# A change to a kernel

A Trainium2 kernel in raw Bass. Each change is traced through the code before it is run; then its result is given, and at the end why.

## The inputs

From the reference program:

~~~python
D_MODEL = 1024
BATCH = 1
SEQ = 256
DEPTH = 2
N_MIXERS = 2
HEAD_DIM = 64
N_HEADS = D_MODEL // HEAD_DIM
N_RWKV = (DEPTH + 1) // 2
N_MOBA = DEPTH // 2
DECAY_LORA = max(32, int(round(1.8 * D_MODEL ** 0.5 / 32)) * 32)
AAA_LORA = max(32, int(round(1.8 * D_MODEL ** 0.5 / 32)) * 32)
GATE_LORA = max(32, int(round(0.6 * D_MODEL ** 0.8 / 32)) * 32)
GN_EPS = HEAD_DIM * 1e-5
MOBA_BLOCK = 256
MOBA_TOPK = 3
Q_CHUNK = 128
ROPE_THETA = 10000.0
D_FF = -(-8 * D_MODEL // (3 * 256)) * 256
ALPHA = (2 * DEPTH) ** 0.25
BETA = (8 * DEPTH) ** -0.25
LN_EPS = 1e-5
DEPTH_2 = 1
N_MEM = 256
D_MIX = D_MODEL
ML_HEADS = 4
ML_DH = D_MIX // 2 // ML_HEADS
ML_W = ML_HEADS * ML_DH
ML_CHUNK = 64
CONV_W = 4
FX_HEADS = 8
FX_DH = (D_MIX - ML_W) // FX_HEADS
FX_W = FX_HEADS * FX_DH
Q_BLOCK = 128
X_HEADS = 4
X_DH = D_MODEL // X_HEADS
D_FF_2 = 4 * D_MODEL
EPS = 1e-6
IN_SIZES = (2 * ML_W, ML_W, ML_W, ML_HEADS, ML_HEADS, FX_W, FX_W, FX_W, FX_HEADS)
def setup_inputs(seed=0):
    out = dict(first_inputs(seed))
    for name, value in second_inputs(seed + 1).items():
        if name != "x":
            out[name + "_2"] = value
    return out
def setup_inputs(seed=0):
    import zlib
    import numpy as np
    out = dict(_drawn_inputs(seed))
    spreads = {}
    factors = {'rwkv_w1': 7.351,
     'rwkv_w2': 7.217,
     'rwkv_a0': 5.047,
     'rwkv_k_k': 7.266,
     'rwkv_k_a': 4.284,
     'rwkv_gn_g': 4.895,
     'rwkv_gn_b': 7.794,
     'ml_conv_b_2': 8.0,
     'ml_b_i_2': 64.0,
     'ml_b_f_2': 31.176,
     'fx_b_f_2': 26.648,
     'ln_x_2': 5.053,
     'ln_mem_2': 3.577}
    for name, (base, spread) in spreads.items():
        noise = np.random.default_rng([zlib.crc32(name.encode()), seed]).standard_normal(out[name].shape)
        drawn = base * np.exp(spread * noise) if base else spread * noise
        out[name] = __import__('jax').numpy.asarray(drawn.astype(out[name].dtype))
    for name, factor in factors.items():
        out[name] = (out[name] * factor).astype(out[name].dtype)
    return out
~~~

## The kernel

This version passes the check below. Parts that the changes do not touch are left out, as marked.

~~~python
from contextlib import ExitStack
import numpy as np
import concourse.bass as bass
from concourse import mybir
F32 = mybir.dt.float32
F32R = mybir.dt.float32r
ALU = mybir.AluOpType
ACT = mybir.ActivationFunctionType
AX_X = mybir.AxisListType.X
P = 128
T = 256
TT = T // P
C = 1024
KT = C // P
HD = 64
NEG = -1.0e30
SLAB = 2048
RAW = 3
WS = 3
# ... lines 20 to 29 left out
HB = 64
NL = 6
# ... lines 32 to 72 left out
    def tall(src, layer, n):
        return [("tall", src, layer, 2 * i, 0) for i in range(n)]
# ... lines 75 to 120 left out
    at, out = 0, {}
# ... lines 122 to 126 left out
def over(ap, n):
    return ap.unsqueeze(1).broadcast_to([ap.shape[0], n, ap.shape[1]])
def along(ap, n):
    return ap.unsqueeze(2).broadcast_to([ap.shape[0], ap.shape[1], n])
def build(nc, d, out, upto=99):
    plan, first = weight_plan()
    n_slabs = len(plan)
    with ExitStack() as ctx:
        def sb(name, shape, dt=F32, where=None):
            return (where or ctx).enter_context(nc.sbuf_tensor(name, shape, dt))
        def sem(name):
            return ctx.enter_context(nc.semaphore(name))
        ps = ctx.enter_context(nc.psum_tensor("ps", [P, 8, 512], F32))
        w_raw = sb("w_raw", [P, RAW, SLAB])
        w_hi = sb("w_hi", [P, WS, SLAB], F32R)
        w_lo = sb("w_lo", [P, WS, SLAB], F32R)
        x_tm = sb("x_tm", [P, TT, C])
        mix_hi = sb("mix_hi", [P, KT, T], F32R)
        mix_lo = sb("mix_lo", [P, KT, T], F32R)
# ... lines 146 to 154 left out
        eps_c = sb("eps_c", [P, 3])
# ... lines 156 to 160 left out
        with ExitStack() as a_rw:
            ar = sb("ar", [P, KT, TT, 2, P], where=a_rw)
            k_fm, r_fm = (ar[:, :, :, n, :].rearrange("p a t c -> p (a t) c") for n in range(2))
            rk_sel = sb("rk_sel", [P, KT, 2], where=a_rw)
            v_tm = sb("v_tm", [P, TT, C], where=a_rw)
# ... lines 166 to 180 left out
            with ExitStack() as a:
# ... lines 182 to 188 left out
                gn_g = sb("gn_g", [P, 256], where=a)
                gn_b = sb("gn_b", [P, 256], where=a)
                sw, av, kk, cum, cprev, e_pos, e_neg, kmod, norm_k, b_ta, k_ta = (
# ... lines 192 to 197 left out
                u_m = sb("u_m", [P, 256], where=a)
                sa_m = sb("sa_m", [P, TT, 256], where=a)
                state = sb("state", [P, 2, HD], where=a)
# ... lines 201 to 209 stand in the diff
            at, m = cols_r[name]
            return rw_c[:, at + lo:at + (n or m)]
        a_m = ctx.enter_context(ExitStack())
# ... lines 213 to 245 left out
            bias = sb("bias", [P, 4, 3 * P], where=a)
# ... lines 247 to 262 left out
        hi_done, lo_done, slab_done = sem("hi_done"), sem("lo_done"), sem("slab_done")
        dve_step, act_step, pool_step = sem("dve_step"), sem("act_step"), sem("pool_step")
        consts_loaded, par_loaded, x_loaded, xt_loaded = (
            sem("consts_loaded"), sem("par_loaded"), sem("x_loaded"), [sem("xt_loaded0"), sem("xt_loaded1")])
# ... lines 267 to 269 left out
        def wait_slab(eng, i, r=0, per=0):
            eng.wait_ge(lo_done, i + 1 + r * per)
        def wview(w, i, kind):
            v = w[:, i % WS, :]
            return v.rearrange("p (k n) -> p k n", k=8 if kind == "wide" else 2)
        pe_step = sem("pe_step")
        HEADS = [0, 2, 1, 3]
        mixed_ready = sem("mixed_ready")
        mix_hi_done, mix_lo_done = sem("mix_hi_done"), sem("mix_lo_done")
        lora1_mm, lora1_out = sem("lora1_mm"), sem("lora1_out")
        proj_taken = sem("proj_taken")
        chain_ready, chain_taken = sem("chain_ready"), sem("chain_taken")
        side_ready, side_act, side_dve = sem("side_ready"), sem("side_act"), sem("side_dve")
        kk2_ready, rkr_ready, cum_ready, exp_done, prep_ready = (
            sem(n) for n in ("kk2_ready", "rkr_ready", "cum_ready", "exp_done", "prep_ready"))
        inv_ready = [sem(f"inv_ready{t}") for t in range(TT)]
# ... lines 286 to 303 stand in the diff
        def side_steps(g, slot):
            steps = [(g + 1 if k in PREP else g - 2 if k == S_YT else g - 1 if k == S_G else g, k) for k in SIDE_SLOTS[slot]]
            return [(n, k) for n, k in steps if 0 <= n < 4]
        def v_bank(i):
# ... lines 308 to 314 stand in the diff
        def wait_side(eng, n):
            by_dve = side_order[n][1] in BY_DVE
            count = sum((k in BY_DVE) == by_dve for _, k in side_order[:n + 1])
            eng.wait_ge(side_dve if by_dve else side_act, count)
        INV = 1 + SLOTS
        INVR = SLOTS
        MIXES = [("r", 0), ("k", 2), ("w", 1), ("a", 4), ("v", 3), ("g", 5)]
        stat_ready, sd_ready, xn_ready, tr_ready, xfm_ready, xhi_ready, xlo_ready, xtm_ready = (
            sem(n) for n in ("stat_ready", "sd_ready", "xn_ready", "tr_ready", "xfm_ready", "xhi_ready",
                             "xlo_ready", "xtm_ready"))
        gain_loaded = sem("gain_loaded")
        ffn_act, ffn_taken, hid_hi_done, hid_ready = (
            sem(n) for n in ("ffn_act", "ffn_taken", "hid_hi_done", "hid_ready"))
        p_taken = sem("p_taken")
# ... lines 329 to 338 left out
        bank_done = sem("bank_done")
        rstd_ready, xn0_ready, xn_act, xn_dve = sem("rstd_ready"), sem("xn0_ready"), sem("xn_act"), sem("xn_dve")
        mem_loaded, final_ready = sem("mem_loaded"), sem("final_ready")
        NORMS = [
# ... lines 343 to 350 left out
        def ffn_slabs(name, j):
            s0, n = FFN[name][:2]
            w = 1 if name == "ff2" else 2
            at = s0 + (w + 1) * j - (1 if j else 0)
# ... lines 355 to 359 left out
        O_MOBA, O_FX, O_X = 0, 4, 8
        O_ML = 4
        CAUSAL = [(0, 0, P), (1, P, 3 * P)]
# ... lines 363 to 368 stand in the diff
            count = [0]
            def link(ins):
                count[0] += 1
                ins.then_inc(s, 1)
                eng.wait_ge(s, count[0])
# ... lines 374 to 376 left out
        def _(sp):
            def load_wa(g):
                for dst, src in ((w2, d["w2"]), (a2, d["a2"])):
                    sp.dma_start(dst[:, :], src[:, 256 * g:256 * g + 256]).then_inc(lora2_loaded, 16)
            def load_g(g):
# ... lines 382 to 389 stand in the diff
            def load(i, r=0, per=0):
                if i >= RAW:
                    wait_slab(sp, i - RAW, r, per)
                src = d["weights"][i + r * per] if per else d["weights"][i]
# ... lines 394 to 400 stand in the diff
                    sp.wait_ge(mix_lo_done, 4)
                    load_wa(0)
                    load_g(0)
                if i == 16:
                    for g in range(1, 4):
                        sp.wait_ge(side_ready, side_at(g - 1, S_A) + 1)
# ... lines 407 to 417 stand in the diff
                    load(i, r, 6)
            for i in range(18 + 6 * rounds, n_slabs):
                load(i)
        @block.scalar
        def _(act):
            link = chain(act, act_step)
            def hi(i, r=0, per=0):
                if i >= n_slabs:
                    return
                act.wait_ge(raw_loaded[i % RAW], 16 * (i // RAW + 1) + r * (16 * per // RAW))
                if i >= WS:
                    act.wait_ge(slab_done, i - WS + 1 + r * per)
                nc.scalar.copy(w_hi[:, i % WS, :], w_raw[:, i % RAW, :]).then_inc(hi_done, 1)
# ... lines 431 to 489 left out
            def exponentials(g):
# ... lines 491 to 495 left out
                nc.scalar.activation(sdec[:, g, :], sdec[:, g, :], ACT.Exp, scale=-DECAY).then_inc(exp_done, 1)
            def side_step(g, k):
                z = side(g, k)
                if k in (S_W, S_A):
                    name, dst = (("rwkv_w0", sw), ("rwkv_a0", av))[k == S_A]
                    for m in range(2):
                        ins = nc.scalar.activation(dst[:, 2 * m:2 * m + 2, :], z[:, T * m:T * m + T].rearrange(
                            "p (t c) -> p t c", t=2), ACT.Sigmoid, bias=pcol(name, 2 * g + m))
                elif k == S_KK:
                    ins = nc.scalar.activation(norm_k[:, :, :], z.rearrange("p (a b) -> p a b", a=4), ACT.Sqrt)
                elif k == S_BON:
                    ins = nc.scalar.copy(bon[:, g, :], z[:, 0:8])
                elif k == S_BK:
                    ins = nc.scalar.copy(bk_tm[:, g % 2, :, :, :].rearrange("p a b c -> p (a b c)"), z)
# ... lines 510 to 522 stand in the diff
                low, high = slice(0, HB), slice(HB, P)
                if k in (C_U0, C_U1):
                    ins = nc.scalar.copy(u_m[low, :], z[low, 0:256])
                elif k in (C_V0, C_V1):
                    ins = nc.scalar.copy(u_m[high, :], z[high, 0:256])
                elif k in (C_SA0, C_SA1):
                    ins = nc.scalar.copy(sa_m[low, k == C_SA1, :], z[low, 0:256])
                elif k in (C_SB0, C_SB1):
                    ins = nc.scalar.copy(sa_m[high, k == C_SB1, :], z[high, 0:256])
                elif k == C_ST:
                    for m in range(2):
# ... lines 534 to 544 stand in the diff
            side_step(0, S_A)
            side_step(0, S_KK)
# ... lines 547 to 552 left out
            for g in range(4):
# ... lines 554 to 556 left out
                for slot in range(SLOTS):
                    for n, k in chain_steps(g, slot):
                        chain_step(n, k)
                    for n, k in side_steps(g, slot):
                        if k not in BY_DVE:
                            side_step(n, k)
                    if slot == 2 and g < 3:
# ... lines 564 to 578 stand in the diff
                name, g_at, b_at, e, mean = NORMS[q]
                for t in range(TT):
# ... lines 581 to 584 left out
                    if mean:
                        nc.scalar.activation(sd[:, t:t + 1], mv[:, t, 1:2], ACT.Sqrt, bias=eps_c[:, e:e + 1]).then_inc(sd_ready, 1)
                    else:
                        link(nc.scalar.activation(xn[:, t, :], src[:, t, :], ACT.Square, accum_out=square[:, t:t + 1]))
                        nc.scalar.activation(sd[:, t:t + 1], square[:, t:t + 1], ACT.Sqrt, scale=1.0 / C,
                                             bias=eps_c[:, e:e + 1]).then_inc(sd_ready, 1)
# ... lines 591 to 593 left out
                    at = slice(0, 512) if t else slice(0, C)
# ... lines 595 to 600 left out
            def feature_major(q, i):
                name, g_at, b_at, e, mean = NORMS[q]
                act.wait_ge(tr_ready, 4 * FM_NORMS.index(q) + i + 1)
                for m in range(2):
                    k = 2 * i + m
                    z = ps[:, 4 + i, T * m:T * m + T]
                    if b_at:
                        ins = nc.scalar.activation(x_fm[:, k, :], z, ACT.Identity, scale=pcol(g_at[0], g_at[1] + k),
                                                   bias=pcol(b_at[0], b_at[1] + k))
# ... lines 610 to 612 left out
            def high_part(q, i):
                if i in (1, 2):
                    act.wait_ge(xfm_ready, 2 * FM_NORMS.index(q) + i)
                nc.scalar.copy(x_hi[:, 2 * i:2 * i + 2, :], x_fm[:, 2 * i:2 * i + 2, :]).then_inc(xhi_ready, 1)
# ... lines 617 to 623 left out
            def load_gain(which, layer, q):
                if q:
# ... lines 626 to 632 stand in the diff
            def ffn(name):
                s0, n, h0, per, rounds = FFN[name]
                slabs = per * (2 if name == "ff2" else 3)
                def step(j, r=0):
                    up, down = ffn_slabs(name, j)
                    if j < n:
                        act.wait_ge(slab_done, up[0] + 1 + r * slabs)
# ... lines 640 to 805 left out
        def _(pool):
            plink = chain(pool, pool_step)
            def operands(g):
# ... lines 809 to 824 left out
                tt(r_fm[:, k4, :], r_fm[:, k4, :], e_pos[:, :, :], ALU.mult).then_inc(prep_ready, 1)
            def outputs(g):
                at = slice(256 * g, 256 * g + 256)
                tt = nc.gpsimd.tensor_tensor
                pool.wait_ge(ymean_ready, g + 1)
                plink(tt(y_sb[:, :, :], y_sb[:, :, :], along(ymean[:, :], HD), ALU.subtract))
                tt(y_sq[:, :, :], y_sb[:, :, :], y_sb[:, :, :], ALU.mult).then_inc(ysq_ready, 1)
                pool.wait_ge(yvar_ready, g + 1)
                v8 = v_tm[:, :, at].rearrange("p t (h c) -> p t h c", c=HD)
                for t in range(TT):
                    tt(y_sq[:, 4 * t:4 * t + 4, :], v8[:, t], along(bon[:, g, 4 * t:4 * t + 4], HD), ALU.mult)
# ... lines 836 to 842 stand in the diff
                wait_side(pool, side_at(g, S_G))
                tt(flat(y_sb), flat(y_sb), g_sb[:, :, :], ALU.mult).then_inc(y_ready, 1)
            operands(0)
            for g in range(4):
                if g < 3:
                    operands(g + 1)
                if g:
# ... lines 850 to 860 stand in the diff
                plink(nc.gpsimd.tensor_tensor(x_tm[:, t, :], xn[:, t, :], gain[:, 0, :], ALU.mult))
                nc.gpsimd.tensor_tensor(x_tm[:, t, :], x_tm[:, t, :], gain[:, 1, :], ALU.add).then_inc(xtm_ready, 1)
# ... lines 863 to 866 left out
        def _(dve):
# ... lines 868 to 872 left out
            def lo(i, r=0, per=0):
                if i >= n_slabs:
                    return
                dve.wait_ge(hi_done, i + 1 + r * per)
                V.tensor_tensor(w_lo[:, i % WS, :], w_raw[:, i % RAW, :], w_hi[:, i % WS, :].bitcast(F32),
                                ALU.subtract).then_inc(lo_done, 1)
# ... lines 879 to 935 left out
            def modified_k(g):
                wait_side(dve, side_at(g, S_A))
                dve.wait_ge(side_ready, side_at(g, S_KK) + 1)
                for m in range(2):
                    at = slice(2 * m, 2 * m + 2)
# ... lines 941 to 943 left out
                V.scalar_tensor_tensor(kmod[:, :, :], kmod[:, :, :], 1.0, k_fm[:, 4 * g:4 * g + 4, :],
                                       ALU.add, ALU.mult).then_inc(kmod_ready, 1)
            def normalized_k(g, m):
                at = slice(2 * m, 2 * m + 2)
                wait_side(dve, side_at(g, S_KK))
                link(V.tensor_scalar(norm_k[:, at, :], norm_k[:, at, :], 1e-12, None, ALU.max))
                link(V.reciprocal(norm_k[:, at, :], norm_k[:, at, :]))
                V.tensor_tensor(kk[:, at, :], kk[:, at, :], norm_k[:, at, :], ALU.mult).then_inc(kk_ready, 1)
            def a_tilde(g):
                dve.wait_ge(exp_done, g + 1)
                dve.wait_ge(kk_ready, 2 * g + 2)
                dve.wait_ge(kmod_ready, g + 1)
# ... lines 956 to 962 stand in the diff
                dve.wait_ge(ysq_ready, g + 1)
                V.tensor_reduce(yvar[:, :], y_sq[:, :, :], AX_X, ALU.add).then_inc(yvar_ready, 1)
# ... lines 965 to 991 stand in the diff
                dve.wait_ge(side_ready, n + 1)
                V.tensor_tensor(dd[:, :, 0, :, :], ps[:, side_bank(n), :].rearrange("p (t h c) -> p t h c", t=TT, h=4),
                                rc("level0").unsqueeze(1).unsqueeze(1).broadcast_to([P, TT, 4, HB]), ALU.mult).then_inc(side_dve, 1)
                wait_side(dve, side_at(g, S_NT))
                link(V.tensor_tensor(dd[:, :, 1, :, :], nt_m[:, :, :, :],
                                     rc("level0T").unsqueeze(1).unsqueeze(1).broadcast_to([P, TT, 4, HB]), ALU.mult))
                for t in range(TT):
                    eight = dd[:, t, :, :, :].rearrange("p d h c -> p (d h) c")
                    V.tensor_tensor(eight, eight, over(rc("ident_h"), 8), ALU.add).then_inc(inv_taken[t], 1)
            def take_pair(g, k):
                t, n = int(k in (S_BA1, S_KA1)), side_at(g, k)
                for q in range(2):
                    dve.wait_ge(side_ready, n + q + 1)
                    z = ps[:, side_bank(n + q), :].rearrange("p (h s c) -> p h s c", h=2, s=2)
                    at = slice(2 * q, 2 * q + 2)
# ... lines 1007 to 1033 left out
            for g in range(4):
                take_scores(g)
                for slot in range(SLOTS):
# ... lines 1037 to 1051 left out
                    if g:
                        if slot == 5:
                            y_mean(g - 1)
                        elif slot == 6:
# ... lines 1056 to 1066 stand in the diff
                if t and n:
                    dve.wait_ge(slab_done, last_slab + 1)
                else:
                    dve.wait_ge(bank_done, 3 * (product - 1) + 2 * t + n + 1)
                at = src[:, t, 512 * n:512 * n + 512]
                return V.scalar_tensor_tensor(at, at, scale, ps[:, base + 2 * t + n, :], ALU.mult, ALU.add)
            def norm_tokens(q, src, scale=None, last_slab=None, product=None):
                name, g_at, b_at, e, mean = NORMS[q]
                def add(t, n):
# ... lines 1076 to 1399 left out
        def _(pe):
            def three(out, hi_l, lo_l, hi_r, lo_r, start, stop):
                nc.tensor.matmul(out, hi_l, hi_r, start=start, stop=False)
                nc.tensor.matmul(out, hi_l, lo_r, start=False, stop=False)
                return nc.tensor.matmul(out, lo_l, hi_r, start=False, stop=stop)
# ... lines 1405 to 1424 left out
            def tall_half(i, hi_x, lo_x, start, stop, t, base=0, r=0, per=0, signal=False):
                if t == 0:
                    wait_slab(pe, i, r, per)
                wh, wl = wview(w_hi, i, "tall"), wview(w_lo, i, "tall")
                for n in range(2):
                    for k in range(2):
                        f, c = slice(P * t, P * t + P), slice(512 * n, 512 * n + 512)
                        last = three(ps[:, base + 2 * t + n, :], hi_x[:, k, f], lo_x[:, k, f], wh[:, k, c], wl[:, k, c],
                                     start and k == 0, stop and k == 1)
                    if t and n:
                        last.then_inc(slab_done, 1)
                    elif signal:
                        last.then_inc(bank_done, 1)
            def tall(i, hi_x, lo_x, start, stop, base=0, r=0, per=0):
                for t in range(TT):
                    tall_half(i, hi_x, lo_x, start, stop, t, base, r, per, signal=stop)
# ... lines 1441 to 1461 left out
            def chain_bank(g, k):
                n = chain_at(g, k)
                if n >= 2:
                    pe.wait_ge(chain_taken, n - 1)
                return ps[:, n % 2, :]
            def free_side(n):
# ... lines 1468 to 1475 stand in the diff
                return slice(HB * h, HB * h + HB)
            def side_step(g, k):
                n = side_at(g, k)
                z = free_side(n)
                b_t, k_t = b_tm[g % 2], k_tm[g % 2]
                if k in (S_W, S_A):
                    pe.wait_ge(lora2_loaded, 32 * (g + 1))
                    w, src = ((w2, tanh_w), (a2, lora_a))[k == S_A]
                    for m in range(2):
                        last = mm(z[:, T * m:T * m + T], w[:, P * m:P * m + P], src[:, :], start=True, stop=True)
                elif k == S_KK:
                    pe.wait_ge(kk2_ready, g + 1)
                    last = mm(z, rc("headones"), kmod[:, :, :].rearrange("p a b -> p (a b)"), start=True, stop=True)
                elif k == S_BON:
                    pe.wait_ge(rkr_ready, g + 1)
                    for t in range(TT):
                        for m in range(2):
                            last = mm(z[:, 4 * t + 2 * m:4 * t + 2 * m + 2], sw[:, 2 * m + t, :], rk_sel[:, 2 * g + m, :],
                                      start=True, stop=True)
                elif k == S_BK:
                    pe.wait_ge(prep_ready, g + 1)
                    for s, src in ((0, b_t), (1, k_t)):
# ... lines 1498 to 1504 stand in the diff
                elif k in PAIRS:
                    t, src = int(k in (S_BA1, S_KA1)), b_t if k in (S_BA0, S_BA1) else k_t
                    both = (z, free_side(n + 1))
                    for m in range(2):
                        for q in range(2):
                            f = slice(HD * q, HD * q + HD)
                            last = mm(both[q][:, T * m:T * m + T], src[f, 2 * m + t, :],
                                      ar[f, 2 * g + m, t, :, :].rearrange("p s c -> p (s c)"), start=True, stop=True)
# ... lines 1513 to 1522 stand in the diff
                n = side_at(g, S_AB)
                ab, nt = free_side(n), free_side(n + 1)
                b_t = b_tm[g % 2]
                for phase in range(2):
                    for t in range(TT):
                        for m in range(2):
                            for hf in range(2):
                                for z, q in ((ab, phase), (nt, 1 - phase)):
                                    f, s = slice(HD * q, HD * q + HD), 2 * q + m
                                    at = slice(256 * t + HB * s, 256 * t + HB * s + HB)
# ... lines 1533 to 1541 left out
            def chain_step(g, k):
                z = chain_bank(g, k)
                dd, rb_g, akrk_g, off_g = dd_m[g % 2], rb_m[g % 2], akrk_m[g % 2], off_m[g % 2]
                v = lambda t, h: v_tm[:, t, 256 * g + HD * h:256 * g + HD * h + HD]
                t = int(k in (C_U1, C_SA1, C_V1, C_SB1))
                if k in (C_U0, C_U1):
                    if t:
# ... lines 1549 to 1560 stand in the diff
                    pe.wait_ge(inv_taken[t], INV * (g + 1))
                    for s, h in enumerate(HEADS):
# ... lines 1563 to 1578 stand in the diff
                                  start=False, stop=s == 3)
                elif k == C_ST:
                    pe.wait_ge(chain_taken, chain_at(g, k))
                    for h in range(4):
                        q, m = head(h)
                        o = z[q, HD * m:HD * m + HD]
# ... lines 1585 to 1601 stand in the diff
                wide_tm(i, rx_hi, rx_lo, v_bank(i))
                if i == 8:
# ... lines 1604 to 1611 left out
            for g in range(4):
                pe.wait_ge(a_ready, g + 1)
                pe.wait_ge(prep_ready, g + 1)
# ... lines 1615 to 1617 left out
                for slot in range(SLOTS):
                    n, dd = slot // 2 + 1, dd_m[g % 2]
                    links = chain_steps(g, slot)
                    for t in range(TT):
                        pe.wait_ge(inv_taken[t], INV * g + 1 + slot)
# ... lines 1623 to 1669 stand in the diff
                    if t:
                        pe.wait_ge(xn_act, n + 1)
# ... lines 1672 to 1895 left out
    for i, (kind, src, layer, r0, c0) in enumerate(plan):
# ... lines 1897 to 1923 left out
    for which, names in CONST_SETS.items():
# ... lines 1925 to 1937 left out
~~~

## The check

Each version is built for the chip and then run in the instruction-level simulator with its race detector on. The run must end, and the outputs must be finite and agree with the reference within bounds. A version can fail by a data race, a semaphore race, a deadlock, NaN or inf, wrong values, a read of memory that it has not written, or a refusal by the build. The simulator fills memory that was never written with NaN and refuses most reads of bytes that still belong to an earlier tile. The race detector takes semaphore waits and drains, with what follows from them, as order. Queue order serves between TensorE's matmuls and transposes, except in the row-tile case below; on another engine it does not order a compute instruction's write after an earlier compute instruction's read, whatever the distance. It also counts as data races, when nothing orders them, two engines on one PSUM bank and 32-partition quadrant, reads included; two matmuls from different row tiles of one tiling mode into one bank and quadrant; and two Pool instructions in which different Q7 cores both read or both write the same 16 partitions, the cores being counted from each operand's start partition. A wait on an engine's compute instruction covers its earlier compute instructions. Most reads of SBUF or PSUM bytes last written under another tensor's name are refused, padding included.

## Change 1, to the kernel above

~~~diff
--- before.py
+++ after.py
@@ -201,9 +201,12 @@
                 smid = sb("smid", [P, 4], where=a)
                 sdec = sb("sdec", [P, 4, 2], where=a)
                 bon = sb("bon", [P, 4, TT * 4], where=a)
-                ymean, yvar, ysd, yrs = (sb(n, [P, TT * 4], where=a) for n in ("ymean", "yvar", "ysd", "yrs"))
+                ymean, yvar, ysd, yrs, last_mean, last_var, last_sd, last_rs = (sb(n, [P, TT * 4], where=a) for n in (
+                    "ymean", "yvar", "ysd", "yrs", "last_mean", "last_var", "last_sd", "last_rs"))
             g_sb, y_sq, y_fm, y_sb = (w_raw[:, RAW - 1, 512 * n:512 * n + 512].rearrange("p (a b) -> p a b", a=m)
                                 for n, m in ((0, TT), (1, TT * 4), (2, 2), (3, TT * 4)))
+            y_last, y_last_sq = (z[:, :, :].rearrange("p a (b c) -> p (a b) c", c=HD) for z in (norm_k, cum))
+            g_last = kmod[:, :, :].rearrange("p (t a) c -> p t (a c)", t=TT)
             b_tm, k_tm, rb_m = (b_ta, b_tb), (k_ta, k_tb), (rb_a, rb_b)
             akrk_m = (x_tm[:, :, :].rearrange("p t (h s c) -> p t h s c", h=4, s=2), akrk_b)
         def rc(name, lo=0, n=None):
@@ -286,18 +289,20 @@
         inv_taken = [sem(f"inv_taken{t}") for t in range(TT)]
         yvar_ready, ysd_ready, y_ready, rwkv_lo_done = (
             sem(n) for n in ("yvar_ready", "ysd_ready", "y_ready", "rwkv_lo_done"))
-        bonus_ready = sem("bonus_ready")
+        bonus_ready, gn_loaded = sem("bonus_ready"), sem("gn_loaded")
         gate_lora_loaded, cprev_ready, kmod_ready, kk_ready, a_ready, ymean_ready, ysq_ready, yrs_ready = (
             sem(n) for n in ("gate_lora_loaded", "cprev_ready", "kmod_ready", "kk_ready", "a_ready", "ymean_ready",
                              "ysq_ready", "yrs_ready"))
-        (C_U0, C_SA0, C_V0, C_SB0, C_ST, C_U1, C_SA1, C_V1, C_SB1, C_Y) = CHAIN = range(10)
-        chain_at = lambda g, k: len(CHAIN) * g + k
-        (S_W, S_A, S_KK, S_BON, S_BK, S_AB, S_NT, S_BA0, S_KA0, S_BA1, S_KA1, S_G, S_YT) = range(13)
+        (C_U0, C_SA0, C_V0, C_SB0, C_ST, C_Y0, C_U1, C_SA1, C_V1, C_SB1, C_Y1) = range(11)
+        CHAIN = (C_U0, C_SA0, C_V0, C_SB0, C_ST, C_U1, C_SA1, C_V1, C_SB1, C_Y0, C_Y1)
+        LAST_CHAIN = (C_U0, C_SA0, C_V0, C_SB0, C_ST, C_Y0, C_U1, C_SA1, C_V1, C_SB1, C_Y1)
+        chain_at = lambda g, k: len(CHAIN) * g + (CHAIN if g < 3 else LAST_CHAIN).index(k)
+        (S_W, S_A, S_KK, S_BON, S_BK, S_AB, S_NT, S_BA0, S_KA0, S_BA1, S_KA1, S_G, S_YT, S_YU) = range(14)
         PAIRS = (S_BA0, S_KA0, S_BA1, S_KA1)
         BY_DVE = (S_AB,) + PAIRS
         SLOTS = 2 * (NL - 1)
         PREP = (S_W, S_A, S_KK, S_BON, S_BK)
-        CHAIN_SLOTS = [(C_U0, C_SA0), (C_V0, C_SB0), (C_ST, C_U1), (C_SA1, C_V1), (C_SB1, C_Y)]
+        CHAIN_SLOTS = [(C_U0, C_SA0), (C_V0, C_SB0), (C_ST, C_U1), (C_SA1, C_V1), (C_SB1, C_Y0), (C_Y1,)]
         SIDE_SLOTS = [(S_W,), (S_A,), (S_KK,), (S_YT,), (S_BA0,), (S_KA0, S_G), (S_BON,), (S_BA1,), (S_KA1, S_BK), ()]
         def chain_steps(g, slot):
             return [(g - 1, k) for k in CHAIN_SLOTS[slot]] if g and slot < len(CHAIN_SLOTS) else []
@@ -308,7 +313,7 @@
             return 2 + i % 2
         side_order = []
         for n, k in [(0, k) for k in PREP] + [x for g in range(4) for x in [(g, S_AB), (g, S_NT)] + [
-                y for slot in range(SLOTS) for y in side_steps(g, slot)]] + [(2, S_YT), (3, S_G), (3, S_YT)]:
+                y for slot in range(SLOTS) for y in side_steps(g, slot)]] + [(3, S_G), (2, S_YT), (3, S_YT), (3, S_YU)]:
             side_order += [(n, k)] * (2 if k in PAIRS else 1)
         side_at = lambda g, k: side_order.index((g, k))
         side_bank = lambda n: 6 + n % 2
@@ -363,6 +368,8 @@
         FULL = [(0, 0, T), (1, T, 2 * T)]
         BLOCKS = {"causal": [(0, 0, 0), (P, 1, 0), (2 * P, 1, 1)],
                   "full": [(0, 0, 0), (T, 1, 0), (P, 0, 1), (T + P, 1, 1)]}
+        def tok(t):
+            return slice(P * t, P * t + P)
         def pcol(name, n=0):
             return par[:, PCOL[name] + n:PCOL[name] + n + 1]
         def chain(eng, s):
@@ -382,8 +389,10 @@
                 at = slice(256 * g, 256 * g + 256)
                 for dst, src in ((g2, d["g2"][0:P]), (g2b, d["g2"][P:GLORA])):
                     sp.dma_start(dst[:, :], src[:, at]).then_inc(gate_lora_loaded, 16)
+                if g:
+                    sp.wait_ge(y_ready, g)
                 for dst, src in ((gn_g, d["gn_g"]), (gn_b, d["gn_b"])):
-                    sp.dma_start(dst[:, :], src[:, at].partition_broadcast(P)).then_inc(gate_lora_loaded, 16)
+                    sp.dma_start(dst[:, :], src[:, at].partition_broadcast(P)).then_inc(gn_loaded, 16)
             sp.dma_start(par[:, :], d["params"]).then_inc(par_loaded, 16)
             for n, k in enumerate((slice(0, KT // 2), slice(KT // 2, KT))):
                 sp.dma_start(xt[:, k, :], d["xT"][:, k]).then_inc(xt_loaded[n], 16)
@@ -394,7 +403,7 @@
                 sp.dma_start(w_raw[:, i % RAW, :], src).then_inc(raw_loaded[i % RAW], 16)
             for i in range(18):
                 if i == 17:
-                    sp.wait_ge(rwkv_lo_done, 4)
+                    sp.wait_ge(rwkv_lo_done, 5)
                 load(i)
                 if i == 11:
                     sp.wait_ge(lora1_mm, 3)
@@ -407,11 +416,10 @@
                         load_wa(g)
                     for g in range(1, 4):
                         sp.wait_ge(side_ready, side_at(g - 1, S_G) + 1)
-                        sp.wait_ge(y_ready, g)
+                        if g == 3:
+                            sp.wait_ge(chain_ready, chain_at(2, C_Y1) + 1)
+                            sp.dma_start(x_tm[:, :, :], d["x"]).then_inc(x_loaded, 16)
                         load_g(g)
-                        if g == 3:
-                            sp.wait_ge(chain_ready, chain_at(2, C_Y) + 1)
-                            sp.dma_start(x_tm[:, :, :], d["x"]).then_inc(x_loaded, 16)
             rounds = (n_slabs - 18) // 6
             with sp.Fori(0, rounds) as r:
                 for i in range(18, 24):
@@ -510,13 +518,16 @@
                 elif k == S_NT:
                     ins = nc.scalar.copy(nt_m[:, :, :, :].rearrange("p t h c -> p (t h c)"), z)
                 elif k == S_G:
-                    ins = nc.scalar.copy(g_sb[:, :, :], z.rearrange("p (a b) -> p a b", a=2))
+                    if g == 3:
+                        act.wait_ge(prep_ready, 4)
+                    ins = nc.scalar.copy((g_sb if g < 3 else g_last)[:, :, :], z.rearrange("p (a b) -> p a b", a=2))
                 else:
-                    z = z.rearrange("p (a b) -> p a b", a=2)
+                    f = slice(0, T) if g < 3 else tok(int(k == S_YU))
+                    z = z.rearrange("p (a b) -> p a b", a=2)[:, :, f]
                     if g:
                         act.wait_ge(rwkv_lo_done, g)
-                    nc.scalar.copy(y_fm[:, :, :], z)
-                    ins = nc.scalar.copy(mix_hi[:, 2 * g:2 * g + 2, :], z)
+                    nc.scalar.copy(y_fm[:, :, f], z)
+                    ins = nc.scalar.copy(mix_hi[:, 2 * g:2 * g + 2, f], z)
                 ins.then_inc(side_act, 1)
             def chain_step(g, k):
                 z = chain_bank(g, k)
@@ -534,11 +545,14 @@
                         ins = nc.scalar.activation(state[:, m, :], z[:, HD * m:HD * m + HD], ACT.Copy,
                                                    scale=sdec[:, g, m:m + 1])
                 else:
-                    ins = nc.scalar.copy(y_sb[:, :, :], z.rearrange("p (h c) -> p h c", h=8))
+                    t = int(k == C_Y1)
+                    ins = nc.scalar.copy((y_sb if g < 3 else y_last)[:, 4 * t:4 * t + 4, :], z[:, 0:256].rearrange("p (h c) -> p h c", h=4))
                 ins.then_inc(chain_taken, 1)
-            def deviation(g):
-                act.wait_ge(yvar_ready, g + 1)
-                nc.scalar.activation(ysd[:, :], yvar[:, :], ACT.Sqrt, bias=eps_c[:, 1:2], scale=1.0 / HD).then_inc(ysd_ready, 1)
+            def deviation(g, t=0):
+                act.wait_ge(yvar_ready, g + 1 + t)
+                at = slice(0, 8) if g < 3 else slice(4 * t, 4 * t + 4)
+                sd_y, var_y = (ysd, yvar) if g < 3 else (last_sd, last_var)
+                nc.scalar.activation(sd_y[:, at], var_y[:, at], ACT.Sqrt, bias=eps_c[:, 1:2], scale=1.0 / HD).then_inc(ysd_ready, 1)
             squares(0)
             take_proj(8)
             side_step(0, S_W)
@@ -564,15 +578,20 @@
                         exponentials(g + 1)
                     if slot == 7 and g:
                         deviation(g - 1)
-            chain_step(3, C_U0)
-            side_step(2, S_YT)
-            for k in CHAIN[1:]:
+            for k in LAST_CHAIN:
                 chain_step(3, k)
-            side_step(3, S_G)
-            deviation(3)
-            for i in range(2):
-                hi(first["rwkv_o"] + i + WS)
+                if k == C_ST:
+                    hi(first["rwkv_o"] + WS)
+                elif k == C_U1:
+                    deviation(3, 0)
+                elif k == C_SA1:
+                    side_step(3, S_G)
+                elif k == C_V1:
+                    side_step(2, S_YT)
             side_step(3, S_YT)
+            deviation(3, 1)
+            hi(first["rwkv_o"] + 1 + WS)
+            side_step(3, S_YU)
             def after(i, r=0, per=0):
                 hi(i + WS, r, per)
             def norm_tokens(q, src):
@@ -626,7 +645,7 @@
                     act.wait_ge(xtm_ready, 2 * q)
                 else:
                     act.wait_ge(slab_done, first["rkv"] + 12)
-                    act.wait_ge(y_ready, 4)
+                    act.wait_ge(y_ready, 5)
                 for n, s in enumerate(("g", "b")):
                     nc.scalar.dma_start(gain[:, n, :], d[f"{which}_{s}"][layer:layer + 1, :].partition_broadcast(P))\
                         .then_inc(gain_loaded, 16)
@@ -836,7 +855,7 @@
                 pool.wait_ge(yrs_ready, g + 1)
                 plink(tt(y_sb[:, :, :], y_sb[:, :, :], along(yrs[:, :], HD), ALU.mult))
                 flat = lambda y: y[:, :, :].rearrange("p (t h) c -> p t (h c)", t=TT)
-                pool.wait_ge(gate_lora_loaded, 64 * (g + 1))
+                pool.wait_ge(gn_loaded, 32 * (g + 1))
                 plink(tt(flat(y_sb), flat(y_sb), over(gn_g[:, :], TT), ALU.mult))
                 plink(tt(flat(y_sb), flat(y_sb), over(gn_b[:, :], TT), ALU.add))
                 plink(tt(flat(y_sb), flat(y_sb), flat(y_sq), ALU.add))
@@ -850,11 +869,17 @@
                     outputs(g - 1)
             pool.wait_ge(prep_ready, 4)
             wait_side(pool, side_at(3, S_BON))
-            e4 = e_pos[:, :, :].rearrange("p (t a) (h c) -> p t (a h) c", t=TT, c=HD)
+            tt = nc.gpsimd.tensor_tensor
+            offset, factor = (e[:, :, :].rearrange("p (t a) c -> p t (a c)", t=TT) for e in (e_pos, e_neg))
             for t in range(TT):
-                ins = nc.gpsimd.tensor_tensor(e4[:, t], v_tm[:, t, 768:1024].rearrange("p (h c) -> p h c", c=HD),
-                                              along(bon[:, 3, 4 * t:4 * t + 4], HD), ALU.mult)
-            ins.then_inc(bonus_ready, 1)
+                ins = tt(offset[:, t].rearrange("p (h c) -> p h c", c=HD),
+                         v_tm[:, t, 768:1024].rearrange("p (h c) -> p h c", c=HD), along(bon[:, 3, 4 * t:4 * t + 4], HD), ALU.mult)
+            plink(ins)
+            pool.wait_ge(gn_loaded, 128)
+            plink(tt(offset, offset, over(gn_b[:, :], TT), ALU.add))
+            wait_side(pool, side_at(3, S_G))
+            tt(factor, g_last[:, :, :], over(gn_g[:, :], TT), ALU.mult)
+            tt(offset, offset, g_last[:, :, :], ALU.mult).then_inc(bonus_ready, 1)
             def gain_offset(q, t):
                 pool.wait_ge(xlo_ready, 4 * FM_NORMS.index(q) + 4)
                 pool.wait_ge(gain_loaded, 32 * (q + 1))
@@ -956,7 +981,7 @@
                 V.scalar_tensor_tensor(k_fm[:, 4 * g:4 * g + 4, :], kk[:, :, :], -1.0, cprev[:, :, :],
                                        ALU.mult, ALU.mult).then_inc(a_ready, 1)
             def y_mean(g):
-                dve.wait_ge(chain_taken, chain_at(g, C_Y) + 1)
+                dve.wait_ge(chain_taken, chain_at(g, C_Y1) + 1)
                 link(V.tensor_reduce(ymean[:, :], y_sb[:, :, :], AX_X, ALU.add))
                 V.tensor_scalar(ymean[:, :], ymean[:, :], 1.0 / HD, None, ALU.mult).then_inc(ymean_ready, 1)
             def y_variance(g):
@@ -965,27 +990,27 @@
             def y_scale(g):
                 dve.wait_ge(ysd_ready, g + 1)
                 V.reciprocal(yrs[:, :], ysd[:, :]).then_inc(yrs_ready, 1)
-            def mix_out_low(g):
-                wait_side(dve, side_at(g, S_YT))
-                V.tensor_tensor(mix_lo[:, 2 * g:2 * g + 2, :], y_fm[:, :, :], mix_hi[:, 2 * g:2 * g + 2, :].bitcast(F32),
+            def mix_out_low(g, k=S_YT):
+                wait_side(dve, side_at(g, k))
+                f = slice(0, T) if g < 3 else tok(int(k == S_YU))
+                V.tensor_tensor(mix_lo[:, 2 * g:2 * g + 2, f], y_fm[:, :, f], mix_hi[:, 2 * g:2 * g + 2, f].bitcast(F32),
                                 ALU.subtract).then_inc(rwkv_lo_done, 1)
-            def last_outputs():
-                y_mean(3)
-                dve.wait_ge(ymean_ready, 4)
-                link(V.tensor_tensor(y_sb[:, :, :], y_sb[:, :, :], along(ymean[:, :], HD), ALU.subtract))
-                V.tensor_tensor(y_sq[:, :, :], y_sb[:, :, :], y_sb[:, :, :], ALU.mult).then_inc(ysq_ready, 1)
-                y_variance(3)
-                y2 = y_sb[:, :, :].rearrange("p (t h) c -> p t (h c)", t=TT)
-                dve.wait_ge(gate_lora_loaded, 256)
-                y_scale(3)
-                dve.wait_ge(yrs_ready, 4)
-                link(V.tensor_tensor(y_sb[:, :, :], y_sb[:, :, :], along(yrs[:, :], HD), ALU.mult))
-                link(V.tensor_tensor(y2, y2, over(gn_g[:, :], TT), ALU.mult))
-                link(V.tensor_tensor(y2, y2, over(gn_b[:, :], TT), ALU.add))
+            def last_outputs(t):
+                at = slice(4 * t, 4 * t + 4)
+                y, mean, y2 = y_last[:, at, :], last_mean[:, at], y_last_sq[:, at, :]
+                dve.wait_ge(chain_taken, chain_at(3, (C_Y0, C_Y1)[t]) + 1)
+                link(V.tensor_reduce(mean, y, AX_X, ALU.add))
+                link(V.scalar_tensor_tensor(y, along(mean, HD), -1.0 / HD, y, ALU.mult, ALU.add))
+                link(V.tensor_tensor(y2, y, y, ALU.mult))
+                V.tensor_reduce(last_var[:, at], y2, AX_X, ALU.add).then_inc(yvar_ready, 1)
+                dve.wait_ge(ysd_ready, 4 + t)
+                link(V.reciprocal(last_rs[:, at], last_sd[:, at]))
+                link(V.tensor_tensor(y, y, along(last_rs[:, at], HD), ALU.mult))
                 dve.wait_ge(bonus_ready, 1)
-                link(V.tensor_tensor(y2, y2, e_pos[:, :, :].rearrange("p (t a) c -> p t (a c)", t=TT), ALU.add))
-                wait_side(dve, side_at(3, S_G))
-                V.tensor_tensor(y2, y2, g_sb[:, :, :], ALU.mult).then_inc(y_ready, 1)
+                flat2 = y.rearrange("p h c -> p (h c)")
+                link(V.tensor_tensor(flat2, flat2, e_neg[:, 2 * t:2 * t + 2, :].rearrange("p a c -> p (a c)"), ALU.mult))
+                V.tensor_tensor(flat2, flat2, e_pos[:, 2 * t:2 * t + 2, :].rearrange("p a c -> p (a c)"), ALU.add)\
+                 .then_inc(y_ready, 1)
             def take_scores(g):
                 dd = dd_m[g % 2]
                 n = side_at(g, S_AB)
@@ -1056,11 +1081,13 @@
                             y_variance(g - 1)
                         elif slot == 8:
                             y_scale(g - 1)
+            lo(first["rwkv_o"] + WS)
+            last_outputs(0)
             mix_out_low(2)
-            last_outputs()
-            for i in range(2):
-                lo(first["rwkv_o"] + i + WS)
+            last_outputs(1)
             mix_out_low(3)
+            lo(first["rwkv_o"] + 1 + WS)
+            mix_out_low(3, S_YU)
             def after(i, r=0, per=0):
                 lo(i + WS, r, per)
             def add_product(src, scale, t, n, last_slab, product, base=0):
@@ -1468,8 +1495,6 @@
                 if n >= 2:
                     wait_side(pe, n - 2)
                 return ps[:, side_bank(n), :]
-            def tok(t):
-                return slice(P * t, P * t + P)
             def head(h):
                 return slice(HD * (h % 2), HD * (h % 2) + HD), h // 2
             def halves_of(h):
@@ -1498,7 +1523,7 @@
                         for m in range(2):
                             last = nc.tensor.transpose(z[:, P * (2 * s + m):P * (2 * s + m) + P], src[:, 2 * m, :], ident)
                 elif k == S_G:
-                    pe.wait_ge(gate_lora_loaded, 64 * (g + 1))
+                    pe.wait_ge(gate_lora_loaded, 32 * (g + 1))
                     for t in range(TT):
                         mm(z[:, T * t:T * t + T], sig_g[:, tok(t)], g2[:, :], start=True, stop=False)
                         last = mm(z[:, T * t:T * t + T], sig_g2[:, tok(t)], g2b[:, :], start=False, stop=True)
@@ -1513,10 +1538,10 @@
                             if m and q == 0:
                                 last.then_inc(side_ready, 1)
                 else:
-                    pe.wait_ge(y_ready, g + 1)
-                    y2 = y_sb[:, :, :].rearrange("p (t h) c -> p t (h c)", t=TT)
+                    pe.wait_ge(y_ready, g + 1 + (k == S_YU))
+                    y2 = (y_sb if g < 3 else y_last)[:, :, :].rearrange("p (t h) c -> p t (h c)", t=TT)
                     for m in range(2):
-                        for t in range(TT):
+                        for t in range(TT) if g < 3 else (int(k == S_YU),):
                             last = nc.tensor.transpose(z[:, T * m + P * t:T * m + P * t + P], y2[:, t, P * m:P * m + P], ident)
                 last.then_inc(side_ready, 1)
             def near_scores(g):
@@ -1549,12 +1574,15 @@
                         pe.wait_ge(chain_taken, chain_at(g, C_ST) + 1)
                     for s, h in enumerate(HEADS):
                         q, m = head(h)
-                        o = z[0:HB, HD * h:HD * h + HD]
+                        at = slice(HD * h, HD * h + HD)
                         if t:
                             if s == 2:
                                 fence(last)
-                            mm(o, ar[q, 2 * g + m, t, 0, 0:HB], state[q, m, :], start=True, stop=False)
-                        last = mm(o, akrk_g[:, t, s, 0, 0:HB], v(t, h), start=not t, stop=True)
+                            for f in (halves_of(0), halves_of(1)):
+                                mm(z[f, at], ar[q, 2 * g + m, t, 0, f], state[q, m, :], start=f.start == 0 or s == 0, stop=False)
+                        for f in (halves_of(1), halves_of(0)):
+                            last = mm(z[f, at], akrk_g[:, t, s, 0, f], v(t, h), start=not t and (f.start == 0 or s == 0),
+                                      stop=f.start == 0)
                 elif k in (C_SA0, C_SA1, C_SB0, C_SB1):
                     half = halves_of(int(k in (C_SB0, C_SB1)))
                     pe.wait_ge(chain_taken, chain_at(g, k))
@@ -1563,16 +1591,6 @@
                         last = mm(z[half, HD * h:HD * h + HD], dd[half, t, 0, s, :], u_m[half, HD * h:HD * h + HD],
                                   start=True, stop=True)
                 elif k in (C_V0, C_V1):
-                    for s, h in enumerate(HEADS):
-                        q, m = head(h)
-                        o = z[HB:P, HD * h:HD * h + HD]
-                        if t:
-                            if s == 2:
-                                fence(last)
-                            mm(o, ar[q, 2 * g + m, t, 0, HB:P], state[q, m, :], start=s == 0, stop=False)
-                        last = mm(o, akrk_g[:, t, s, 0, HB:P], v(t, h), start=not t and s == 0, stop=False)
-                    if t:
-                        fence(last)
                     pe.wait_ge(chain_taken, chain_at(g, k))
                     for s, h in enumerate(HEADS):
                         last = mm(z[HB:P, HD * h:HD * h + HD], off_g[:, t, s, :], sa_m[0:HB, t, HD * h:HD * h + HD],
@@ -1585,17 +1603,20 @@
                         mm(o, bk_tm[:, g % 2, 0, m, q], sa_m[:, 0, HD * h:HD * h + HD], start=True, stop=False)
                         last = mm(o, bk_tm[:, g % 2, 1, m, q], v(0, h), start=False, stop=True)
                 else:
-                    pe.wait_ge(chain_taken, chain_at(g, k))
-                    for t in range(TT):
-                        for s, h in enumerate(HEADS):
-                            q, m = head(h)
-                            if t and s in (0, 2):
+                    t = int(k == C_Y1)
+                    pe.wait_ge(chain_taken, chain_at(g, (C_SB0, C_SB1)[t]) + 1)
+                    for s, h in enumerate(HEADS):
+                        q, m = head(h)
+                        at = slice(HD * h, HD * h + HD)
+                        if t:
+                            if s == 2:
                                 fence(last)
-                            o = z[:, 256 * t + HD * h:256 * t + HD * h + HD]
-                            if t:
-                                mm(o, ar[q, 2 * g + m, t, 1, :], state[q, m, :], start=True, stop=False)
-                            mm(o, rb_g[:, t, s], sa_m[:, t, HD * h:HD * h + HD], start=not t, stop=False)
-                            last = mm(o, akrk_g[:, t, s, 1, :], v(t, h), start=False, stop=True)
+                            for f in (halves_of(0), halves_of(1)):
+                                mm(z[f, at], ar[q, 2 * g + m, t, 1, f], state[q, m, :], start=True, stop=False)
+                        for f in (halves_of(0), halves_of(1)):
+                            mm(z[f, at], rb_g[:, t, s, f], sa_m[:, t, at], start=not t, stop=False)
+                        for f in (halves_of(0), halves_of(1)):
+                            last = mm(z[f, at], akrk_g[:, t, s, 1, f], v(t, h), start=False, stop=True)
                 last.then_inc(chain_ready, 1)
             for i in range(8, 12):
                 pe.wait_ge(proj_taken, i - 1)
@@ -1623,47 +1644,56 @@
                         if slot == 0:
                             wait_side(pe, side_at(g, S_NT))
                         for h in range(4):
-                            for hf in range(2):
-                                f, at = halves_of(hf), slice(HB * h, HB * h + HB)
-                                if slot % 2 == 0:
+                            at = slice(HB * h, HB * h + HB)
+                            if slot % 2 == 0:
+                                for f in (halves_of(0), halves_of(1)):
                                     last = mm(ps[f, 2 + 2 * t, at], nt_m[f, t, h], dd[f, t, 0, h], start=True, stop=True)
-                                else:
-                                    if n < NL - 1:
+                            else:
+                                if n < NL - 1:
+                                    for f in (halves_of(0), halves_of(1)):
                                         mm(ps[f, 3 + 2 * t, 256 + HB * h:256 + HB * h + HB], w_m[f, t, h], dd[f, t, 1, h],
                                            start=True, stop=True)
+                                for f in (halves_of(0), halves_of(1)):
                                     last = mm(ps[f, 3 + 2 * t, at], dd[f, t, 1, h], w_m[f, t, h], start=True, stop=True)
                         last.then_inc(inv_ready[t], 1)
-                        if links:
-                            chain_step(*links[t])
+                        for step in links[t:t + 1]:
+                            chain_step(*step)
                     for m, k in side_steps(g, slot):
                         side_step(m, k)
-            def out_part(i, t):
-                tall_half(first["rwkv_o"] + i, mix_hi[:, 2 * i:2 * i + 2, :], mix_lo[:, 2 * i:2 * i + 2, :], i == 0, False, t, 2)
+            def out_unit(i, t, n):
+                wait_slab(pe, first["rwkv_o"] + i)
+                wh, wl = wview(w_hi, first["rwkv_o"] + i, "tall"), wview(w_lo, first["rwkv_o"] + i, "tall")
+                f, c = tok(t), slice(512 * n, 512 * n + 512)
+                for k in range(2):
+                    last = three(ps[:, 2 + 2 * t + n, :], mix_hi[:, 2 * i + k, f], mix_lo[:, 2 * i + k, f], wh[:, k, c], wl[:, k, c],
+                                 i == 0 and k == 0, i == 3 and k == 1)
+                if t and n:
+                    last.then_inc(slab_done, 1)
+                elif i == 3:
+                    last.then_inc(bank_done, 1)
+            units = [(i, t, n) for i in range(3) for t in range(TT) for n in range(2)]
             chain_step(3, C_U0)
-            side_step(2, S_YT)
             for t in range(TT):
                 pe.wait_ge(inv_taken[t], INV * 4)
             pe.wait_ge(rwkv_lo_done, 2)
-            out_part(0, 0)
-            chain_step(3, C_SA0)
-            out_part(0, 1)
-            chain_step(3, C_V0)
-            out_part(1, 0)
-            chain_step(3, C_SB0)
-            out_part(1, 1)
-            chain_step(3, C_ST)
+            for k, unit in zip((C_SA0, C_V0, C_SB0, C_ST, C_Y0, C_U1, C_SA1), units):
+                out_unit(*unit)
+                chain_step(3, k)
+            side_step(3, S_G)
+            out_unit(*units[7])
+            chain_step(3, C_V1)
+            side_step(2, S_YT)
+            chain_step(3, C_SB1)
             pe.wait_ge(rwkv_lo_done, 3)
-            out_part(2, 0)
-            chain_step(3, C_U1)
-            chain_step(3, C_SA1)
-            chain_step(3, C_V1)
-            chain_step(3, C_SB1)
-            chain_step(3, C_Y)
-            out_part(2, 1)
-            side_step(3, S_G)
-            side_step(3, S_YT)
-            pe.wait_ge(rwkv_lo_done, 4)
-            tall(first["rwkv_o"] + 3, mix_hi[:, 6:8, :], mix_lo[:, 6:8, :], False, True, 2)
+            out_unit(*units[8])
+            chain_step(3, C_Y1)
+            for unit in units[9:]:
+                out_unit(*unit)
+            for t, k in enumerate((S_YT, S_YU)):
+                side_step(3, k)
+                pe.wait_ge(rwkv_lo_done, 4 + t)
+                for n in range(2):
+                    out_unit(3, t, n)
             def transposes(q):
                 n = FM_NORMS.index(q)
                 for t in range(TT):
~~~

### Trace

1. Hunks in order.
   - Allocation: four new [P,8] tiles; `y_last` over `norm_k`, `y_last_sq` over `cum`, `g_last` over `kmod`.
   - Semaphores: `gn_loaded` is split from `gate_lora_loaded`. C_Y becomes Y0/Y1, the last group gets `LAST_CHAIN`, and S_YU is new.
   - SP: `y_ready` wait moved into `load_g`, x load moved earlier, slab 17 waits for `rwkv_lo_done` 5.
   - ACT: S_G(3) goes to `g_last`, YT/YU copy halves, Y copies are per t, and the tail is reordered.
   - Pool: offset in `e_pos`, factor in `e_neg`.
   - DVE: `last_outputs(t)`, split `mix_out_low`.
   - PE: U also opens V's high half, V loses its first part, Y is per t, the inverse loop is reordered, and the out projection becomes units on banks 2-5.

2. Chain numbering. For g<3: U0 0, SA0 1, V0 2, SB0 3, ST 4, U1 5, SA1 6, V1 7, SB1 8, Y0 9, Y1 10. For g=3: Y0 5, U1 6, SA1 7, V1 8, SB1 9, Y1 10. U and V lie two apart in both, so `ps[:, n % 2, :]` is one bank. SA lies between them on the other bank. Slots now hold 2,2,2,2,2,1 steps, and `links[t:t + 1]` is empty at slot 5, t=1. ACT walks the same `chain_steps`.

3. Does U's low half destroy the open high half? High starts only at s=0; low starts at every s. By the Trainium skill's PSUM page a start clears bits over the bank and only the written quadrants. Low is quadrants 0-1, high 2-3. For s=1..3 high finds clear bits on its columns and overwrites, then akrk adds at t=1. At t=0 akrk high starts at s=0 only. V adds with start=False and stops at s=3. Nothing between touches that bank's high quadrants, so the sum survives.

4. V lost `if t: fence(last)`. U1 at s=2,3 uses `ar[q...]` on row tile 64 into high quadrants; V1 uses `sa_m[0:HB...]`, row tile 0. V1 waits `pe.wait_ge(chain_taken, chain_at(g, k))`, so SA1 has been taken by ACT, which needed SA1's `chain_ready`. That completion covers U1. Inside U1 and Y1 the change of row tile is at s=2, where the fence stands. Y1's dropped fence at s=0: `chain_bank` requires step n-2 (SB1 for g<3, V1 for g=3) taken, so nothing is in flight in that bank.

5. Y values. Y0 has rb start=True for both halves, then akrk adds; each start falls after the preceding head's group is complete. Y1 has state, rb, akrk. Y1 waits for SB1+1, so both halves of `sa_m[:, 1]` exist. ACT reads `z[:, 0:256]`, which is exactly what was written.

6. Is akrk's high part ready for U? Before U0(3), BA1 waited on the second KA0. U1(3) precedes S_G; the wait `inv_taken[t]` ≥ 44 belongs to slot 9, while KA1 is taken at slot 8. The DVE slot body is left out in part, but the printed loop runs by slot, so the DVE signal comes after those takes.

7. Side order: (3,G),(2,YT),(3,YT),(3,YU). PE issues G after SA1, YT(2) after V1, then YT, YU. ACT takes G after SA1, YT(2) after V1, YT, YU. They match. Alternating banks 6/7 are protected by the wait on n-2.

8. DMA counts. Gate: two transfers, 32 per group, PE waits 32(g+1). The next gate load follows S_G(g-1) on PE. gn: 32 per group, issued after `y_ready` g, after Pool's reads and its wait for 32g. No two groups share either count in flight. x goes into `x_tm`, which is akrk of groups 0 and 2. The wait `chain_at(2, C_Y1) + 1` covers the last read; group 3 uses `akrk_b`.

9. Is the tail a deadlock? PE: U0(3), unit(0,0,0) SA0, (0,0,1) V0, (0,1,0) SB0, (0,1,1) ST. That fourth unit brings `slab_done` to 13. ACT's hi(15) after ST needs 13, and DVE's lo(15) follows it. Y0 is then taken; DVE raises `yvar_ready` to 4, ACT's deviation(3,0) raises `ysd_ready` to 4, then SA1 and G. Pool needs G(3) and `gn_loaded` 128. The latter follows `y_ready` 3 from outputs(2). `bonus_ready` releases DVE, `y_ready` becomes 4, and mix_out_low(2) needs YT(2), which depends on `y_ready` 3 and, through ACT's deviation(3,0), on `yvar_ready` 4, which DVE raises before mix_out_low(2). PE waits `rwkv_lo_done` 3 only after issuing SB1. No cycle there.

10. End of the tail: ACT puts side_step(3,YT) before deviation(3,1). PE's YT(3) needs `y_ready` 4 and units 9-11, not deviation 1. ACT then produces `ysd_ready` 5; DVE raises `y_ready` to 5, then `rwkv_lo_done` 4. hi(16) needs `slab_done` 14, given by unit 7. PE does (3,0,*), YU, waits 5, then (3,1,*). This also closes.

11. Could `y_ready` increments from Pool and DVE be confused? DVE's fourth follows `bonus_ready`, signalled after Pool's third. The new fifth is on DVE too.

12. Borrowed bytes. ACT writes `norm_k` only after chain Y0(3); PE waited `a_ready` and `prep_ready` 4 in group 3, which follow the normalization. The same chain covers `cum` before DVE writes squares. `kmod` gets its own `prep_ready` 4 wait. `e_neg` is overwritten by Pool after `prep_ready` 4 and after S_G(3). All are read under their own names, after the new writes.

13. `y_fm` halves: ACT's YT(3) waits for `rwkv_lo_done` 3, so group 2's low part is done; YU writes the other tokens. `w_raw` slot 2 is reloaded only at count 5, the total of increments: 0,1,2,3 and YU.

14. Arithmetic: sum·(-1/64)+y, squares summed, sqrt(var/64+eps), then y·rstd·(gn_g·g)+(gn_b+bonus)·g. This equals the former expression. Only the last bonus product is linked, but that wait covers the earlier one. `last_outputs` links every dependent pair; the `bonus_ready` signal covers `factor`.

15. Out units: starts once per bank at i=0,k=0, stops at i=3,k=1. `bank_done` rises three times and `slab_done` once per slab, as `add_product` expects. `load_gain` runs on ACT after its YU step, hence after PE's last read of `y_last`.

16. Inverse loop reorder: low rows write low quadrants, high rows high; no row tiles mix. Growth is 128 bytes per partition and one semaphore.

17. Weighing: the riskiest new access is the high-half group held open from U to V across the removed fence. The closing line is `pe.wait_ge(chain_taken, chain_at(g, k))` together with the quadrant-wise clear. Left-out lines could hold a stale count, but no printed line shows a fault. The forecast is a pass.

Verdict before the run: it passes the check (chance of passing: 82 in 100).

### Result

The version passed the check. It also gave the right result on a Trainium2 chip.

## Why change 1 passed

A near version failed with a data race:

~~~text
RaceCondition: Single-core race (core 0)
WRITE(w_raw) without proper synchronization with prior op READ(w_raw) which is Pool instruction #56, but this WRITE is only synchronized with Pool instructions through #49.
Prior Instruction I-1671 :  PL TensorTensor wait:S[side_act]>=29 out=[dt.float32@w_raw_set+5632:[[6144, 128], [1, 512]]] in=[dt.float32@w_raw_set+5632:[[6144, 128], [1, 512]], dt.float32@w_raw_set+4096:[[6144, 128], [1, 512]]] op=AluOpType.mult  update:S[y_ready]++1
Current Instruction I-494 : ACT TensorCopy wait:S[side_ready]>=66 out=[dt.float32@w_raw_set+4096:[[6144, 128], [1, 512]]] in=[dt.float32@ps_set+3584:[[4096, 128], [1, 512]]]  update:S[side_act]++1
~~~

From that version to this one:

~~~diff
--- before.py
+++ after.py
@@ -207,4 +207,5 @@
                                 for n, m in ((0, TT), (1, TT * 4), (2, 2), (3, TT * 4)))
             y_last, y_last_sq = (z[:, :, :].rearrange("p a (b c) -> p (a b) c", c=HD) for z in (norm_k, cum))
+            g_last = kmod[:, :, :].rearrange("p (t a) c -> p t (a c)", t=TT)
             b_tm, k_tm, rb_m = (b_ta, b_tb), (k_ta, k_tb), (rb_a, rb_b)
             akrk_m = (x_tm[:, :, :].rearrange("p t (h s c) -> p t h s c", h=4, s=2), akrk_b)
@@ -518,5 +519,7 @@
                     ins = nc.scalar.copy(nt_m[:, :, :, :].rearrange("p t h c -> p (t h c)"), z)
                 elif k == S_G:
-                    ins = nc.scalar.copy(g_sb[:, :, :], z.rearrange("p (a b) -> p a b", a=2))
+                    if g == 3:
+                        act.wait_ge(prep_ready, 4)
+                    ins = nc.scalar.copy((g_sb if g < 3 else g_last)[:, :, :], z.rearrange("p (a b) -> p a b", a=2))
                 else:
                     f = slice(0, T) if g < 3 else tok(int(k == S_YU))
@@ -876,6 +879,6 @@
             plink(tt(offset, offset, over(gn_b[:, :], TT), ALU.add))
             wait_side(pool, side_at(3, S_G))
-            tt(factor, g_sb[:, :, :], over(gn_g[:, :], TT), ALU.mult)
-            tt(offset, offset, g_sb[:, :, :], ALU.mult).then_inc(bonus_ready, 1)
+            tt(factor, g_last[:, :, :], over(gn_g[:, :], TT), ALU.mult)
+            tt(offset, offset, g_last[:, :, :], ALU.mult).then_inc(bonus_ready, 1)
             def gain_offset(q, t):
                 pool.wait_ge(xlo_ready, 4 * FM_NORMS.index(q) + 4)
~~~

The delicate point is where the last gate product lands. The tail now issues `side_step(3, S_G)` before `side_step(2, S_YT)`. The PE wait for `y_ready` 3 belongs to the latter, and SP's wait for it in `load_g(3)` now stands after the two gate weight loads that S_G(3) needs, so nothing before the gate copy shows that Pool has finished `outputs(2)`.

The near version still copied into `g_sb`. Its message names the pair. Pool instruction #56 multiplies `y_sb` (offset 5632) by `g_sb` (offset 4096) and increments `y_ready`. The ACT copy I-494 writes offset 4096 after `side_ready` 66 and is ordered only through Pool #49.

In the kernel before the change, YT(2) came first on both PE and ACT, so its `y_ready` 3 wait reached ACT before G(3). SP also waited for `y_ready` 3 before it loaded the gate weights of group 3, and PE's wait on `gate_lora_loaded` carried that order too.

Here the copy goes to `g_last`, which lies over `kmod`. `act.wait_ge(prep_ready, 4)` puts it after Pool's last operand preparation, and Pool reads `g_last` for both `factor` and `offset`. Group 2's read of `g_sb` can therefore still be running without harm. The rule is the stated check: a write on one compute engine after a read of the same bytes on another needs an order from waits. The message applies it. Part of `operands` is left out, so that `prep_ready` covers every `kmod` reader is likely, supported by the clean run.

The trace in hindsight. The forecast was right. The deciding facts are split between steps 7 and 12. Step 7 sees G taken before YT(2), and step 12 says "`kmod` gets its own `prep_ready` 4 wait". Neither asks whether group 2's Pool read of `g_sb` was still open, so the reason for `g_last` is missed. The riskiest access named in step 17, the high half held from U to V, is a real risk and is closed soundly by the `chain_taken` wait.

Recounts agree: `inv_taken` 44 is 11 times 4, the fourth unit gives `slab_done` 13 and unit 7 gives 14, and four tiles of 32 bytes make 128. Step 6 rests partly on the unprinted DVE slot body, and step 12 on unprinted operand code. The clean run settles those orders for the simulator.

To carry over. When a producer step is moved ahead of another step in an engine's tail, list the semaphore waits that the overtaken step carried, and check every buffer the moved step writes for a reader on a third engine that only those waits had ordered.
